# A change to a kernel

A Trainium2 kernel in raw Bass. Each change is traced through the code before it is run; then its result is given, and at the end why.

## The inputs

From the reference program:

~~~python
D_MODEL = 1024
BATCH = 1
SEQ = 256
DEPTH = 2
HEAD_DIM = 64
MOBA_HEADS = D_MODEL // (2 * HEAD_DIM)
NSA_HEADS = D_MODEL // (2 * HEAD_DIM)
NSA_KV_GROUPS = 2
NSA_HPG = NSA_HEADS // NSA_KV_GROUPS
MOBA_BLOCK = 256
MOBA_TOPK = 3
CMP_LEN = 32
CMP_STRIDE = 16
SLC_BLOCK = 64
SLC_TOPN = 16
WINDOW = 512
Q_CHUNK = 128
RMS_EPS = 1e-6
NEG = -1e9
FORCE_BONUS = 1e4
MOBA_W = MOBA_HEADS * HEAD_DIM
NSA_W = NSA_HEADS * HEAD_DIM
KV_W = NSA_KV_GROUPS * HEAD_DIM
SPLITS = [MOBA_W] * 4 + [NSA_W] + [KV_W] * 6 + [3 * NSA_HEADS] + [NSA_W]
D_IN = sum(SPLITS)
GRID_W = 64
NA_HEADS = 16
NA_HEAD_DIM = D_MODEL // NA_HEADS
NA_WIN_H = 8
NA_WIN_W = 16
MLA_HEADS = 16
MLA_Q_LORA = D_MODEL // 4
MLA_KV_LORA = D_MODEL // 8
MLA_NOPE = 64
MLA_ROPE = 32
MLA_V = 64
ROPE_THETA = 10000.0
Q_BLOCK = 128
FFN_DIM = 2816
N_EXPERTS = 8
TOP_K = 2
EXPERT_DIM = 1792
NORM_EPS = 1e-6
_drawn_inputs = setup_inputs
def setup_inputs(seed=0):
    out = dict(first_inputs(seed))
    for name, value in second_inputs(seed + 1).items():
        if name != "x":
            out[name + "_2"] = value
    return out
def setup_inputs(seed=0):
    import zlib
    import numpy as np
    out = dict(_drawn_inputs(seed))
    spreads = {}
    factors = {'pe_k': 8.0,
     'na_rpb_2': 8.0,
     'mla_q_norm_2': 8.0,
     'mla_kv_norm_2': 8.0,
     'final_norm_2': 5.639}
    for name, (base, spread) in spreads.items():
        noise = np.random.default_rng([zlib.crc32(name.encode()), seed]).standard_normal(out[name].shape)
        drawn = base * np.exp(spread * noise) if base else spread * noise
        out[name] = __import__('jax').numpy.asarray(drawn.astype(out[name].dtype))
    for name, factor in factors.items():
        out[name] = (out[name] * factor).astype(out[name].dtype)
    return out
~~~

## The kernel

This version passes the check below. Parts that the changes do not touch are left out, as marked.

~~~python
from contextlib import ExitStack
import numpy as np
import concourse.bass as bass
from concourse import mybir
F32 = mybir.dt.float32
F32R = mybir.dt.float32r
ALU = mybir.AluOpType
ACT = mybir.ActivationFunctionType
AX_X = mybir.AxisListType.X
P = 128
D = 1024
S = 256
MT = S // P
KT = D // P
HD = 64
STEP = 2048
RAW = 8
# ... lines 18 to 30 left out
PHASES = ["pre", "lay0", "lay1", "na", "ffn", "mla", "rt", "go"] + EXPERTS + ["more", "end"]
# ... lines 32 to 62 left out
def ada_steps(j):
    return [("ada", j, 0), ("ada", j, 1)]
def layer_steps(gates):
    place = [(6, 0, 0), (7, 0, 1), (8, 1, 0), (8, 1, 1), (9, 2, 0), (10, 2, 1), (10, 3, 0), (11, 3, 1),
             (12, 4, 0), (13, 4, 1), (13, 5, 0), (14, 5, 1)]
# ... lines 68 to 73 stand in the diff
    return out
def na_steps():
    halves = dict(zip(range(2, 14), (x for j in range(6) for x in ada_steps(j))))
# ... lines 77 to 82 left out
def ffn_steps():
    out, n = [], 0
    for s in range(FFN_SLOTS):
        out += [("w", n), ("w", n + 1)]
        n += 2
        if s >= 1:
            out += ada_steps(s - 1) + [("w", n)]
            n += 1
    return out + [("w", n)]
def mla_steps():
# ... lines 93 to 99 stand in the diff
    "ffn": ffn_steps(),
    "mla": mla_steps(),
}
STEPS.update({p: [("w", i) for i in range(3 * MOE_SLOTS)] for p in EXPERTS + ["more"]})
STEPS = {p: STEPS.get(p, []) for p in PHASES}
SPLITS = {p: sum(x[0] == "w" for x in STEPS[p]) for p in PHASES}
PARTS = {p: [x[1] for x in STEPS[p] if x[0] == "ada" and x[2] == 0] for p in PHASES}
# ... lines 107 to 137 left out
        for _ in range(reps):
# ... lines 139 to 151 left out
def raw_released(p, i):
    if STEPS[p][i][0] == "w":
        return "split_used", STEPS[p][i][1]
    return "raw_used", i
# ... lines 156 to 172 stand in the diff
    "bank7": {"lay": 1, "na": 1, "mla": 1},
    "brow": {"pre": 1, "lay": 1, "na": 1, "ffn": 2},
# ... lines 175 to 189 left out
    "consts": {"pre": 2},
    "counted": {"go": 1},
    "cout": {"lay": 2},
    "cout_used": {"lay": 2},
# ... lines 194 to 204 stand in the diff
    "g_tanh": {"lay": 1},
    "gg": {"lay": 1},
# ... lines 207 to 211 left out
    "hi": {"lay": 20, "na": 16, "ffn": 33, "mla": 9, "moe": 21, "more": 21},
    "k_sum": {"mla": 2},
# ... lines 214 to 220 stand in the diff
    "mean_x": {"lay0": 2, "lay1": 3, "na": 3, "ffn": 3, "mla": 3},
    "o_used": {"lay": 6, "na": 4, "mla": 4},
    "out_half": {"ffn": 1},
    "out_m0": {"lay": 1, "na": 1, "ffn": 1, "mla": 1},
    "over": {"go": 1},
    "par_in": {"pre": 1},
    "probs": {"lay": 48, "na": 32, "mla": 32},
    "probs_t": {"lay": 24, "na": 16, "mla": 16},
    "pt": {"lay": 24, "na": 16, "mla": 16},
# ... lines 230 to 236 stand in the diff
    "router": {"mla": 1, "rt": 1},
# ... lines 238 to 289 left out
class Signals:
    def __init__(self, nc, ctx):
        self.nc, self.ctx, self.sems, self.made = nc, ctx, {}, {}
    def sem(self, name):
        if name not in self.sems:
            self.sems[name] = self.ctx.enter_context(self.nc.semaphore(name))
        return self.sems[name]
# ... lines 297 to 308 left out
        self.sg = signals
        self.phase, self.rep = "pre", 0
        self.own, self.kept = {}, {}
    def enter(self, phase, rep=0):
        self.phase, self.rep = phase, rep
        self.own = self.kept[phase] = {}
    def resume(self, phase):
        self.phase, self.rep, self.own = phase, 0, self.kept[phase]
    def at(self, name, k, unit=1):
        v = self.sg.value(name, self.phase, self.rep, k)
        assert not isinstance(v, int) or v > 0, (name, self.phase, k, v)
        return self.sg.sem(name), v * unit
    def inc(self, name, unit=1):
        d = self.sg.made.setdefault(name, {})
        if not (isinstance(self.rep, int) and self.rep):
            d[self.phase] = d.get(self.phase, 0) + 1
        self.own[name] = self.own.get(name, 0) + 1
        return self.sg.sem(name), unit
    def last(self, name):
        return self.at(name, self.own[name])
def build(nc, dram):
    ctx = ExitStack()
    with ctx:
        at = [nc.sbuf_base + (-nc.sbuf_base) % 64]
# ... lines 333 to 339 left out
        raw = sb("raw", [P, RAW, STEP])
# ... lines 341 to 343 left out
        hh = sb("h_hi", [P, KT, S], F32R)
        hl = sb("h_lo", [P, KT, S], F32R)
# ... lines 346 to 348 left out
        acc = sb("acc", [P, 2, 512])
        brow = sb("brow", [1, D])
        par = sb("par", [P, dram["par"].shape[1]])
        cs = sb("cs", [P, 2, KT])
        modc = sb("modc", [P, 3, 16])
        ab = sb("ab", [P, 2, KT])
# ... lines 355 to 399 left out
        xn_l = nc.alloc_sbuf_tensor_at("xn_l", [P, MT, D], F32, offset=y_at)
# ... lines 401 to 436 left out
        row_no, before, token = rc[:, 0:S], rc[:, S:S + P], rc[:, S + P:S + P + MT]
# ... lines 438 to 461 left out
        PS = ctx.enter_context(nc.psum_tensor("PS", [P, 8, 512], F32))
# ... lines 463 to 484 left out
        LPS = [{}, {}]
# ... lines 486 to 496 left out
        sg = Signals(nc, ctx)
        x_rows = nc.dram_tensor("x_rows", (S, D), F32).ap()
        y_rows = nc.dram_tensor("y_rows", (1 + ROUNDS, P, D), F32).ap()
        settled = sg.sem("settled")
# ... lines 501 to 551 left out
        LAY_BANK = (0, 1, 2, 5, 6, 7) + (0, 1, 2, 0, 1, 2, 0, 1, 2, 0)
# ... lines 553 to 562 left out
        def _(sp):
            e = Count(sg)
            def stream(phase, rep, base, stride):
                for i in range(len(STEPS[phase])):
                    if RAW_NEED[phase][i] is not None:
                        sp.wait_ge(*e.at(*RAW_NEED[phase][i]))
# ... lines 569 to 577 stand in the diff
            for p in PHASES[:PHASES.index("more")]:
                if p == "pre":
                    e.enter(p)
                    sp.dma_start(par[:], dram["par"]).then_inc(*e.inc("par_in", 16))
                if p == "moe0":
# ... lines 583 to 600 left out
        def _(pool):
# ... lines 602 to 609 left out
            def mean(a, b, n, name):
# ... lines 611 to 613 left out
                pool.sem_inc(settled)
            def rstd(sq_wait, spans, sums="sq", done="rstd", name="mean_sq"):
                pool.wait_ge(*e.at(sums, sq_wait))
                pool.sem_inc(settled)
# ... lines 618 to 620 left out
            def rstd_halves(col, other, sums, done, name):
                pool.wait_ge(*e.at(sums, 2))
                pool.sem_inc(settled)
                mean(col, col + 1, D, name)
                pool.wait_ge(*e.at(sums, 3))
                pool.sem_inc(settled)
# ... lines 627 to 630 left out
                pool.sem_inc(settled)
                g.tensor_tensor(st[:, s_rs + col:s_rs + col + 1], st[:, s_ms + other:s_ms + other + 1],
                                st[:, s_half:s_half + 1], ALU.pow).then_inc(*e.inc(done))
            for name, n in (("x", MT), ("y", 1), ("split_used", SPL)):
                for _ in range(n):
                    g.memset(spare[:], 0.0).then_inc(*e.inc(name))
                    pool.wait_ge(*e.at(name, e.own[name]))
# ... lines 638 to 650 left out
            pool.wait_ge(*e.at("xn", 2))
# ... lines 652 to 706 left out
        def _(pe):
            t = nc.tensor
            e = Count(sg)
            def mm3(out, lhs, rhs, start, stop):
                t.matmul(out, lhs[0], rhs[0], start=start, stop=False, skip_group_check=True)
                t.matmul(out, lhs[0], rhs[1], start=False, stop=False, skip_group_check=True)
                return t.matmul(out, lhs[1], rhs[0], start=False, stop=stop, skip_group_check=True)
            def arrived(n):
                pe.wait_ge(*e.at("raw_used", STEP_OF_SPLIT[e.phase][n] + 1))
                return wh[:, SPL_AT[e.phase][n], :], wls[RAW_AT[e.phase][STEP_OF_SPLIT[e.phase][n]]]
            def keep_warm(n, bank):
                for _ in range(n):
                    t.matmul(PS[:, bank, :], ident, par[:, 0:512], start=True, stop=True)
            used = {}
            def bank_free(b):
                if used.get(b, 0):
                    pe.wait_ge(*e.at(f"bank{b}", used.get(b, 0)))
                used[b] = used.get(b, 0) + 1
            def tok_pieces(n, banks, width, first=True, fresh=False):
                for kh in range(2):
                    w = arrived(n + kh)
                    for ks in ((0, 1), (2, 3)) if fresh else ((0, 1, 2, 3),):
                        if fresh:
                            pe.wait_ge(*e.at("h", 2 * kh + ks[-1] // 2 + 1))
                        for m in range(MT):
                            if kh == 0 and ks[0] == 0 and first:
                                bank_free(banks[m])
                            for k in ks:
                                kt = kh * 4 + k
                                lhs = [a[:, kt, m * P:(m + 1) * P] for a in (hh, hl)]
                                rhs = [a[:, k * width:(k + 1) * width] for a in w]
                                last = mm3(PS[:, banks[m], 0:width], lhs, rhs, kt == 0, kt == KT - 1)
                                if m == MT - 1 and k == 3:
                                    last.then_inc(*e.inc("split_used"))
                                if k % 2 == 1:
                                    yield
            def feat_pieces(n, banks, order=(0, 1, 2, 3), fresh=False):
                for kh in range(2):
                    w = arrived(n + kh)
                    for ks in ((0, 1), (2, 3)) if fresh else ((0, 1, 2, 3),):
                        if fresh:
                            pe.wait_ge(*e.at("h", 2 * kh + ks[-1] // 2 + 1))
                        for i, f in enumerate(order):
# ... lines 750 to 752 left out
                            for k in ks:
                                kt = kh * 4 + k
                                lhs = [a[:, k * 512 + f * P:k * 512 + (f + 1) * P] for a in w]
                                last = mm3(PS[:, b, (i % 2) * S:(i % 2 + 1) * S], lhs, (hh[:, kt, :], hl[:, kt, :]),
                                           kt == 0 and i % 2 == 0, kt == KT - 1)
                            if i == 3 and ks[-1] == 3:
                                last.then_inc(*e.inc("split_used"))
                            yield
            def tok_slot(n, banks, width, first=True, fresh=False):
                for _ in tok_pieces(n, banks, width, first, fresh):
                    pass
            def feat_slot(n, banks, order=(0, 1, 2, 3), fresh=False):
                for _ in feat_pieces(n, banks, order, fresh):
                    pass
# ... lines 767 to 773 stand in the diff
                                        start=True, stop=True)
                else:
                    if j % 6 == 4:
                        pe.wait_ge(*e.at("brow", 0 if e.phase == "mla" else j // 6 + (e.phase != "lay0"), 16))
# ... lines 778 to 783 stand in the diff
                    for k in range(2):
# ... lines 785 to 789 left out
                pe.wait_ge(*e.at("xn", 1))
# ... lines 791 to 793 left out
                pe.wait_ge(*e.at("xn", 2))
# ... lines 795 to 798 left out
            def layer(l):
                e.resume("lay0") if l == 0 else e.enter("lay1")
                used.clear()
                LP = LPS[l]
# ... lines 803 to 811 left out
                def cmp2():
                    pe.wait_ge(*e.at("cmp_act", 1))
                    pe.sem_inc(settled)
# ... lines 815 to 882 left out
                def out_nsa():
                    for m in range(MT):
                        pe.wait_ge(*e.at("h", 5 + m))
                        for c in range(2):
# ... lines 887 to 890 left out
                            for k in range(4):
                                lhs = [a[:, 4 + k, m * P:(m + 1) * P] for a in (hh, hl)]
                                last = mm3(PS[:, b, :], lhs, [a[:, k * 512:(k + 1) * 512] for a in w], k == 0, False)
                                if m == 1 and k == 3:
                                    last.then_inc(*e.inc("split_used"))
                                if k % 2 == 1:
                                    yield
                def out_moba(m):
                    pe.wait_ge(*e.at("h", 7 + m))
                    for c in range(2):
# ... lines 901 to 904 left out
                        for k in range(4):
                            lhs = [a[:, k, m * P:(m + 1) * P] for a in (hh, hl)]
                            last = mm3(PS[:, PS_OUT[m] + c, :], lhs, [a[:, k * 512:(k + 1) * 512] for a in w],
                                       False, k == 3)
                        if m == 1:
# ... lines 910 to 926 stand in the diff
                fill, out = projections(), out_nsa()
                for i in range(LAY_TICKS):
                    if i == 15:
                        pe.wait_ge(*e.at(f"bank{LAY_BANK[10]}", lay_uses(10)))
                        pe.wait_ge(*e.at(f"bank{LAY_BANK[11]}", lay_uses(11)))
                    if i == 17:
                        pe.wait_ge(*e.at(f"bank{LAY_BANK[12]}", lay_uses(12)))
                        pe.wait_ge(*e.at(f"bank{LAY_BANK[13]}", lay_uses(13)))
                    if i + 1 < LAY_PAIRS:
# ... lines 936 to 942 stand in the diff
                    if i == 2:
# ... lines 944 to 987 left out
            def ffn():
                def down(s):
# ... lines 990 to 995 left out
                    for k, m, c in order:
                        lhs = [a[:, s % 2, k, m * P:(m + 1) * P] for a in (ah, al)]
# ... lines 998 to 1003 left out
                    last.then_inc(*e.inc("split_used"))
# ... lines 1005 to 1016 left out
            def expert(first=False):
                def up(s):
                    for kh in range(2):
# ... lines 1020 to 1026 left out
                        last.then_inc(*e.inc("split_used"))
# ... lines 1028 to 1034 left out
                def down(s):
# ... lines 1036 to 1044 left out
                    last.then_inc(*e.inc("split_used"))
# ... lines 1046 to 1070 left out
            def experts():
# ... lines 1072 to 1083 left out
                pe.wait_ge(*e.at("xn", 0))
# ... lines 1085 to 1098 left out
                with pe.Fori(0, MORE) as rep:
                    e.enter("more", rep)
                    with pe.If(count > rep):
                        expert()
                e.enter("end")
                t.matmul(PS[:, 3, 0:1], ident, ones[:, 0:1], start=True, stop=True).then_inc(*e.inc("downs_done"))
# ... lines 1105 to 1117 stand in the diff
                e.enter("na")
# ... lines 1119 to 1153 left out
                def out_piece(half, m, c):
# ... lines 1155 to 1157 left out
                    for k in range(4):
                        kt = 4 * half + k
                        lhs = [a[:, kt, m * P:(m + 1) * P] for a in (hh, hl)]
                        last = mm3(PS[:, 2 * m + c, :], lhs, [a[:, k * 512:(k + 1) * 512] for a in w],
                                   kt == 0, kt == KT - 1)
                        if k == 3 and m == 1:
                            last.then_inc(*e.inc("split_used"))
# ... lines 1165 to 1255 left out
            def latent():
                e.enter("mla")
                used.clear()
                def down():
                    for kh in range(2):
                        w = arrived(kh)
                        for ks in ((0, 1), (2, 3)) if kh == 0 else ((0, 1, 2, 3),):
                            pe.wait_ge(*e.at("h", 2 * kh + ks[-1] // 2 + 1))
                            for m in range(MT):
                                for k in ks:
                                    kt = kh * 4 + k
                                    lhs = [a[:, kt, m * P:(m + 1) * P] for a in (hh, hl)]
# ... lines 1268 to 1272 left out
                def q_sums(n):
                    w = arrived(n)
                    for j in range(4):
                        bank_free(j)
                        for a in range(2):
                            f = 2 * j + a
                            for k in range(2):
                                lhs = [x_[:, k * D + f * P:k * D + (f + 1) * P] for x_ in w]
# ... lines 1281 to 1284 left out
                def k_sums(half, banks):
                    w = arrived(3)
                    for i, b in enumerate(banks):
                        bank_free(b)
                        for a in range(2):
                            f = 4 * half + 2 * i + a
                            lhs = [x_[:, f * P:(f + 1) * P] for x_ in w]
                            last = mm3(PS[:, b, a * S:(a + 1) * S], lhs, (hh[:, 2, :], hl[:, 2, :]), a == 0, True)
                    last.then_inc(*e.inc("k_sum"))
                def v_sums(half, banks):
                    w = arrived(3)
                    for m, b in enumerate(banks):
                        bank_free(b)
                        lhs = [x_[:, 2, m * P:(m + 1) * P] for x_ in (hh, hl)]
# ... lines 1299 to 1333 left out
                def out_piece(half, m, c):
# ... lines 1335 to 1337 left out
                    for k in range(4):
                        kt = 4 * half + k
                        lhs = [a[:, kt, m * P:(m + 1) * P] for a in (hh, hl)]
# ... lines 1341 to 1436 left out
        def _(act):
# ... lines 1438 to 1440 left out
            def hi_to(n):
                for i in range(done[0], min(n, SPLITS[e.phase])):
                    step = STEP_OF_SPLIT[e.phase][i]
                    r = RAW_AT[e.phase][step]
                    act.wait_ge(*e.at(f"raw_in{r}", sum(q == r for q in RAW_AT[e.phase][:step + 1]), 16))
                    if SPL_NEED[e.phase][i] is not None:
                        act.wait_ge(*e.at(*SPL_NEED[e.phase][i]))
                    a.activation(wh[:, SPL_AT[e.phase][i], :], raws[r], ACT.Copy).then_inc(*e.inc("hi"))
                done[0] = max(done[0], min(n, SPLITS[e.phase]))
# ... lines 1450 to 1470 left out
            def h_hi():
                def scaled(b):
# ... lines 1473 to 1477 left out
                    for k in range(2):
                        kt = 2 * b + k
                        a.activation(hb[:, kt % 4, :], PS[:, 4 + b, k * S:(k + 1) * S], ACT.Identity,
                                     scale=ab[:, 0, kt:kt + 1], bias=ab[:, 1, kt:kt + 1]).then_inc(*e.inc("hb_act"))
                def hi(b):
                    a.activation(hh[:, 2 * b:2 * b + 2, :], hb[:, (2 * b) % 4:(2 * b) % 4 + 2, :],
                                 ACT.Copy).then_inc(*e.inc("h_hi"))
                act.wait_ge(*e.at("ab", 1))
                scaled(1)
                act.wait_ge(*e.at("hb", 1))
# ... lines 1488 to 1493 stand in the diff
                act.wait_ge(*e.at("hb_act", 4))
                hi(3)
                hi_to(LEAD)
            def get_brow(unit):
                act.dma_start(brow[:], dram["brow"][unit]).then_inc(*e.inc("brow", 16))
            def ada_out(j, buf):
                act.wait_ge(*e.at("ada_sum", PARTS[e.phase].index(j) + 1))
                j6 = j % 6
                if j6 < 4:
                    ins = a.activation(modc[:, buf, j6 * 4:j6 * 4 + 4], PS[:, 3, 0:4], ACT.Copy)
                else:
                    ins = a.activation(gate[buf][:, (j6 - 4) * 512:(j6 - 3) * 512], PS[:, 3, :], ACT.Copy)
                ins.then_inc(*e.inc("bank3"))
            def summed(n):
                act.wait_ge(*e.at("split_used", n + 2))
            def ffn():
                for s in range(FFN_SLOTS):
# ... lines 1511 to 1519 left out
                    for f in range(2):
                        q = 2 * s + f
                        act.wait_ge(*e.at(f"bank{gbank(q)}", uses_to(q)))
                        if s >= 2:
                            act.wait_ge(*e.at("split_used", ffn_down(s - 2) + 1))
# ... lines 1525 to 1553 left out
            def expert(block):
# ... lines 1555 to 1559 left out
                act.wait_ge(*e.at("split_used", 0))
# ... lines 1561 to 1610 left out
            e.enter("pre")
            get_brow(0)
            act.wait_ge(*e.at("par_in", 1, 16))
# ... lines 1614 to 1620 stand in the diff
                square(xn_l, m)
# ... lines 1622 to 1637 stand in the diff
                    e.resume("lay1")
                    squares_on(xn_l)
                    act.wait_ge(*e.at("y", 0))
                    act.dma_start(gpost[:], dram["gpost"][1]).then_inc(*e.inc("gpost", 16))
# ... lines 1642 to 1648 stand in the diff
                                           scale=table[:, f:f + 1])
                        if f % 2 == 1:
                            ins.then_inc(*e.inc(f"bank{b}"))
                def out_rows(s, dst):
                    for m in range(MT):
# ... lines 1654 to 1660 stand in the diff
                        b = LAY_BANK[1]
                        for g in range(2):
                            r = slice(g * HD, (g + 1) * HD)
# ... lines 1664 to 1697 left out
                def hi_part(n, half, m, bank):
                    act.wait_ge(*e.at("turned", 4 + n))
                    act.wait_ge(*e.at("split_used", 16))
                    a.activation(hh[:, 4 * half:4 * half + 4, m * P:(m + 1) * P],
                                 PS[:, bank, :].rearrange("p (k s) -> p k s", k=4), ACT.Copy).then_inc(*e.inc("h_hi"))
                def copy_pt(i):
                    n = 2 * PAIRS[i]["nk"]
                    act.wait_ge(*e.at("probs_t", i + 1))
# ... lines 1706 to 1712 stand in the diff
                if l == 0:
                    ada_out(4, 1)
                hi_to(8)
                slot(2)
                gl = vsw[:, :, 256:280]
                for m in range(MT):
                    act.wait_ge(*e.at(f"bank{LAY_BANK[4 + m]}", 1))
# ... lines 1720 to 1763 left out
                following, xn = (("lay1", xn_l), ("na", xn_n))[l]
                start(following)
                e.resume(f"lay{l}")
                for c, col in enumerate((3, 7)):
                    act.wait_ge(*e.at("split_used", 19 + c))
# ... lines 1769 to 1776 left out
            def neighbourhood():
# ... lines 1778 to 1783 left out
                def slot(s):
# ... lines 1785 to 1860 left out
            def latent():
# ... lines 1862 to 1918 left out
                for i in range(MLA_TICKS):
# ... lines 1920 to 1923 left out
                    if i == 0:
                        keys(1, (0, 1))
                        act.wait_ge(*e.at("split_used", 4))
# ... lines 1927 to 1942 left out
            def routing():
# ... lines 1944 to 1952 left out
                def normed(m):
                    act.wait_ge(*e.at("rstd", m + 1))
                    a.activation(xn_f[:, m, :], x[:, m, :], ACT.Copy,
                                 scale=st[:, s_rs + m:s_rs + m + 1]).then_inc(*e.inc("xn"))
                    act.wait_ge(*e.last("xn"))
# ... lines 1958 to 1985 left out
        def _(dve):
# ... lines 1987 to 1989 left out
            def link(ins):
                name = "dve" if e.phase != "end" else "dve_end"
                ins.then_inc(*e.inc(name))
                dve.wait_ge(*e.last(name))
            def raw_to(n):
                ph = e.phase
                for i in range(done[0], min(n, len(STEPS[ph]))):
                    step, r = STEPS[ph][i], RAW_AT[ph][i]
                    if step[0] == "w":
                        s = SPL_AT[ph][step[1]]
                        dve.wait_ge(*e.at("hi", step[1] + 1))
                        v.tensor_tensor(wls[r], raws[r], wh[:, s, :].bitcast(F32),
                                        ALU.subtract).then_inc(*e.inc("raw_used"))
                        dve.wait_ge(*e.last("raw_used"))
# ... lines 2004 to 2012 stand in the diff
                        for k in range(4):
                            kt = kh * 4 + k
                            w = raw[:, r, k * 512:(k + 1) * 512]
                            if kt == 0:
                                ins = v.tensor_scalar(dst, w, c[:, kt:kt + 1], None, ALU.mult)
                            else:
                                ins = v.scalar_tensor_tensor(out=dst, in0=w, scalar=c[:, kt:kt + 1], in1=dst,
                                                             op0=ALU.mult, op1=ALU.add)
                            if k < 3:
                                link(ins)
                            else:
                                ins.then_inc(*e.inc("raw_used"))
                                dve.wait_ge(*e.last("raw_used"))
                    done[0] = i + 1
            def split_to(n):
                ph = e.phase
                n = min(n, SPLITS[ph])
                raw_to(STEP_OF_SPLIT[ph][n - 1] + 1)
# ... lines 2031 to 2033 left out
            def normed(xn, m):
                dve.wait_ge(*e.at("rstd_x", m + 1))
                v.tensor_scalar(xn[:, m, :], x[:, m, :], st[:, s_rs + m:s_rs + m + 1], None,
                                ALU.mult).then_inc(*e.inc("xn"))
                dve.wait_ge(*e.last("xn"))
            def hand_on(following, xn=None):
                block = e.phase
                start(following)
                split_to(1)
# ... lines 2043 to 2049 stand in the diff
                    dve.wait_ge(*e.at("h_hi", b + 1))
                    v.tensor_tensor(hl[:, 2 * b:2 * b + 2, :], hb[:, (2 * b) % 4:(2 * b) % 4 + 2, :],
                                    hh[:, 2 * b:2 * b + 2, :].bitcast(F32), ALU.subtract).then_inc(*e.inc("h"))
                    dve.wait_ge(*e.last("h"))
                def scaled(b):
                    dve.wait_ge(*e.at("turned", b + 1))
                    for k in range(2):
                        kt = 2 * b + k
                        ins = v.tensor_scalar(hb[:, kt % 4, :], PS[:, 4 + b, k * S:(k + 1) * S],
                                              wa[:, kt:kt + 1], wb[:, kt:kt + 1], ALU.mult, ALU.add)
                        if k == 0:
                            link(ins)
                    ins.then_inc(*e.inc("hb"))
                    dve.wait_ge(*e.last("hb"))
# ... lines 2064 to 2072 stand in the diff
                if gpre is not None:
                    link(v.scalar_tensor_tensor(out=ab[:, 0, :], in0=modc[:, buf, 8:16], scalar=1.0, in1=gpre,
                                                op0=ALU.add, op1=ALU.mult))
                else:
                    link(v.tensor_scalar(ab[:, 0, :], modc[:, buf, 8:16], 1.0, None, ALU.add))
                v.tensor_copy(ab[:, 1, :], modc[:, buf, 0:8]).then_inc(*e.inc("ab"))
                dve.wait_ge(*e.last("ab"))
# ... lines 2080 to 2091 left out
            def ffn():
                for s in range(FFN_SLOTS):
                    n = ffn_up(s)
                    split_to(4 if s == 0 else n + 2 + LEAD)
                    dve.wait_ge(*e.at("split_used", n + 2))
# ... lines 2097 to 2168 left out
            def experts():
# ... lines 2170 to 2172 left out
                both = rank[:].rearrange("p m x -> p (m x)")
# ... lines 2174 to 2213 left out
                with dve.Fori(0, MORE) as rep:
                    start("more", rep)
                    with dve.If(count > rep):
                        expert()
                        dve.sem_inc(settled)
# ... lines 2219 to 2247 left out
            e.enter("pre")
            c2 = pcol("cc").rearrange("p (c k) -> p c k", c=2)
# ... lines 2250 to 2262 stand in the diff
                    done[0] = 0
                else:
# ... lines 2265 to 2275 stand in the diff
                if l == 1:
                    gate_post()
                def steps_to(kind, n, half=None):
                    step = ("w", n) if kind == "w" else ("ada", n + 6 * (l == 0), half)
                    raw_to(STEPS[e.phase].index(step) + 1)
                def logits(i):
# ... lines 2282 to 2286 left out
                    dve.sem_inc(settled)
# ... lines 2288 to 2293 left out
                def gate_of(m, c):
                    gates = vsw[:, m, 256:280].rearrange("p (h c) -> p h c", c=3)
# ... lines 2296 to 2349 left out
                def cmp_y(m):
# ... lines 2351 to 2353 left out
                    dst = tmpo[:] if m == 0 else y[:, 1, 512:1024]
# ... lines 2355 to 2397 left out
                def lo_part(n, half, m, bank):
                    dve.wait_ge(*e.at("h_hi", 4 + n))
                    cols = (slice(None), slice(4 * half, 4 * half + 4), slice(m * P, (m + 1) * P))
# ... lines 2401 to 2408 stand in the diff
                    link(v.tensor_copy(kk[0:HD, g:g + 4:3, :], src[:, :, 0:S:2]))
# ... lines 2410 to 2416 left out
                link(v.tensor_copy(kk[:, 2, 0:16], LP["pek"]))
                v.tensor_copy(kk[:, 5, 0:16], LP["pev"]).then_inc(*e.inc("kk"))
                dve.wait_ge(*e.last("kk"))
                split_to(8)
# ... lines 2421 to 2427 stand in the diff
                        logits(i + 1)
# ... lines 2429 to 2469 left out
                following, xn = (("lay1", xn_l), ("na", xn_n))[l]
                hand_on(following)
                halves = [slice(c * 512, (c + 1) * 512) for c in range(2)]
                for c in range(2):
                    dve.wait_ge(*e.at("split_used", 19 + c))
# ... lines 2475 to 2488 left out
            def neighbourhood():
# ... lines 2490 to 2492 left out
                def logits(i):
# ... lines 2494 to 2498 left out
                    dve.sem_inc(settled)
# ... lines 2500 to 2557 left out
            def latent():
# ... lines 2559 to 2562 left out
                own = lambda m: (slice(None), slice(0, 3), slice(m * P, (m + 1) * P))
# ... lines 2564 to 2709 left out
            for m in range(MT):
                other = r8[:, m].unsqueeze(1).broadcast_to([P, 8, 8])
                own = r8[:, m].unsqueeze(2).broadcast_to([P, 8, 8])
# ... lines 2713 to 2793 left out
def kernel(**inputs):
# ... lines 2795 to 2836 left out
    for l in range(2):
# ... lines 2838 to 2840 left out
        slots = [np.concatenate([part(0), part(1), part(2), part(4)], axis=1), q,
# ... lines 2842 to 2847 stand in the diff
        emit(f"lay{l}", blocks, units[0:2] if l == 0 else units[2:3])
# ... lines 2849 to 2917 left out
~~~

## The check

Each version is built for the chip and then run in the instruction-level simulator with its race detector on. The run must end, and the outputs must be finite and agree with the reference within bounds. A version can fail by a data race, a semaphore race, a deadlock, NaN or inf, wrong values, a read of memory that it has not written, or a refusal by the build. The simulator fills memory that was never written with NaN and refuses most reads of bytes that still belong to an earlier tile.

## Change 1, to the kernel above

~~~diff
--- before.py
+++ after.py
@@ -68,6 +68,8 @@
     out = []
     for n in range(20):
         out.append(("w", n))
+        if gates and n == 1:
+            out += ada_steps(1) + ada_steps(3)
         if gates and n in (2, 3, 4, 5):
             out.append(("ada", 4 + (n - 2) // 2, n % 2))
         out += [("ada", j + 6 * gates, half) for after, j, half in place if after == n]
@@ -93,7 +95,7 @@
     out = [("w", n) for n in range(9)]
     return out[:7] + ada_steps(10) + ada_steps(11) + out[7:]
 STEPS = {
-    "pre": [x for j in range(4) for x in ada_steps(j)],
+    "pre": ada_steps(0) + ada_steps(2),
     "lay0": layer_steps(True),
     "lay1": layer_steps(False),
     "na": na_steps(),
@@ -156,17 +158,17 @@
 RAW_AT, RAW_NEED = ring_plan(RAW, {p: len(STEPS[p]) for p in PHASES}, raw_released, widened)
 SPL_AT, SPL_NEED = ring_plan(SPL, SPLITS, lambda p, i: ("split_used", i))
 COUNTS = {
-    "ab": {"lay": 1, "na": 1, "ffn": 1, "mla": 2},
+    "ab": {"lay0": 2, "lay1": 1, "na": 1, "ffn": 1, "mla": 2},
     "act": {"ffn": 22},
     "act_hi": {"ffn": 22, "moe": 7, "more": 7},
     "act_lo": {"moe": 7, "more": 7},
     "act_tok": {"moe": 7, "more": 7},
     "act_turned": {"moe": 7, "more": 7},
-    "ada_sum": {"pre": 4, "lay0": 8, "lay1": 6, "na": 6, "ffn": 10, "mla": 2},
+    "ada_sum": {"pre": 2, "lay0": 10, "lay1": 6, "na": 6, "ffn": 10, "mla": 2},
     "bank0": {"lay": 5, "na": 3, "ffn": 8, "mla": 3},
     "bank1": {"lay": 4, "na": 3, "ffn": 7, "mla": 3},
     "bank2": {"lay": 4, "na": 3, "ffn": 7, "mla": 3},
-    "bank3": {"pre": 4, "lay0": 8, "lay1": 6, "na": 6, "ffn": 10, "mla": 5},
+    "bank3": {"pre": 2, "lay0": 10, "lay1": 6, "na": 6, "ffn": 10, "mla": 5},
     "bank4": {"mla": 1},
     "bank5": {"lay": 1, "na": 1, "mla": 1},
     "bank6": {"lay": 1, "na": 1, "mla": 1},
@@ -194,11 +196,12 @@
     "cprobs": {"lay": 2},
     "cprobs_t": {"lay": 1},
     "cpt": {"lay": 1},
+    "cs_set": {"pre": 1},
     "cs_tanh": {"pre": 1},
     "cscores": {"lay": 1},
     "down_m0": {"mla": 1},
     "downs_done": {"end": 1},
-    "dve": {"pre": 26, "lay0": 94, "lay1": 82, "na": 47, "ffn": 89, "mla": 41, "rt": 10, "go": 23, "moe0": 11, "moe1": 7, "moe2": 7, "moe3": 7, "moe4": 7, "moe5": 7, "moe6": 7, "moe7": 7, "more": 7},
+    "dve": {"pre": 7, "lay0": 107, "lay1": 82, "na": 47, "ffn": 89, "mla": 41, "rt": 10, "go": 23, "moe0": 11, "moe1": 7, "moe2": 7, "moe3": 7, "moe4": 7, "moe5": 7, "moe6": 7, "moe7": 7, "more": 7},
     "dve_end": {"end": 22},
     "final": {"end": 3},
     "fnorm": {"rt": 1},
@@ -214,7 +217,7 @@
     "kk": {"lay": 1},
     "kr": {"mla": 2},
     "kr_set": {"mla": 2},
-    "lc_in": {"pre": 1},
+    "lc_in": {"lay0": 1},
     "logits": {"lay": 48, "na": 32, "mla": 16},
     "mc": {"mla": 1},
     "mean_sq": {"lay": 3, "mla": 4, "rt": 2, "end": 3},
@@ -230,7 +233,7 @@
     "pv": {"lay": 24, "na": 16, "mla": 16},
     "q_sum": {"mla": 6},
     "ranked": {"go": 1},
-    "raw_used": {"pre": 8, "lay0": 36, "lay1": 32, "na": 28, "ffn": 53, "mla": 13, "moe": 21, "more": 21},
+    "raw_used": {"pre": 4, "lay0": 40, "lay1": 32, "na": 28, "ffn": 53, "mla": 13, "moe": 21, "more": 21},
     "rc": {"rt": 1},
     "rexp": {"go": 1},
     "rmax": {"go": 1},
@@ -569,9 +572,9 @@
                     r = RAW_AT[phase][i]
                     src = rep * stride + base + i if not isinstance(rep, int) else base + i
                     sp.dma_start(raws[r], dram["ws"][src]).then_inc(*e.inc(f"raw_in{r}", 16))
-                    if phase == "pre" and i == 3:
+                    if phase == "pre" and i == 1:
                         sp.dma_start(x[:], dram["x"]).then_inc(*e.inc("x_in", 16))
-                    if phase == "pre" and i == len(STEPS[phase]) - 1:
+                    if phase == "lay0" and i == 5:
                         sp.dma_start(lc[:], dram["lc"]).then_inc(*e.inc("lc_in", 16))
             base = 0
             first = None
@@ -767,7 +770,7 @@
             def ada(j):
                 pe.wait_ge(*e.at("raw_used", [i for i, s in enumerate(STEPS[e.phase]) if s == ("ada", j, 1)][0] + 1))
                 bank_free(3)
-                a = acc[:, j % 2, :]
+                a = acc[:, PARTS[e.phase].index(j) % 2, :]
                 if j % 6 < 4:
                     for c in range(4):
                         last = t.matmul(PS[:, 3, c:c + 1], a[:, c * P:(c + 1) * P], ones[:, 0:1],
@@ -778,6 +781,20 @@
                     t.matmul(PS[:, 3, :], ones[:], a, start=True, stop=False)
                     c = (j % 6 - 4) * 512
                     last = t.matmul(PS[:, 3, :], ones[0:1, :], brow[0:1, c:c + 512], start=False, stop=True)
+                last.then_inc(*e.inc("ada_sum"))
+            def ada_direct(j):
+                bank_free(3)
+                for kh in range(2):
+                    i = STEPS[e.phase].index(("ada", j, kh))
+                    r = RAW_AT[e.phase][i]
+                    pe.wait_ge(*e.at(f"raw_in{r}", sum(q == r for q in RAW_AT[e.phase][:i + 1]), 16))
+                    if kh == 0:
+                        pe.wait_ge(*e.at("cs_set", 1))
+                    for c in range(4):
+                        for k in range(4):
+                            last = t.matmul(PS[:, 3, c:c + 1], raw[:, r, k * 512 + c * P:k * 512 + (c + 1) * P],
+                                            cs[:, 0, kh * 4 + k:kh * 4 + k + 1], start=kh == 0 and c == 0 and k == 0,
+                                            stop=kh == 1 and k == 3, skip_group_check=True)
                 last.then_inc(*e.inc("ada_sum"))
             def turn(src, banks_free=4, first=0, second=0, bank=0):
                 def part(b, m):
@@ -910,17 +927,38 @@
                             last.then_inc(*e.inc("split_used"))
                     if m == 0:
                         last.then_inc(*e.inc("out_m0"))
+                def first_half(n):
+                    kh, slot = divmod(n, 2)
+                    w, banks = arrived(n), LAY_BANK[2 * slot:2 * slot + 2]
+                    for ks in ((0, 1, 2, 3),) if slot else ((0, 1), (2, 3)):
+                        if slot == 0:
+                            pe.wait_ge(*e.at("h", 2 * kh + ks[-1] // 2 + 1))
+                        for f in range(4):
+                            b = banks[f // 2]
+                            if kh == 0 and ks[0] == 0 and f % 2 == 0:
+                                bank_free(b)
+                            for k in ks:
+                                kt = kh * 4 + k
+                                lhs = [a[:, k * 512 + f * P:k * 512 + (f + 1) * P] for a in w]
+                                last = mm3(PS[:, b, (f % 2) * S:(f % 2 + 1) * S], lhs, (hh[:, kt, :], hl[:, kt, :]),
+                                           kt == 0 and f % 2 == 0, kt == KT - 1)
+                    last.then_inc(*e.inc("split_used"))
                 if l == 1:
                     turn(xn_l, first=4)
                 keep_warm(2, 0)
-                feat_slot(0, LAY_BANK[0:2], fresh=True)
-                feat_slot(2, LAY_BANK[2:4])
+                first_half(0)
+                first_half(1)
+                if l == 0:
+                    ada(1)
+                    ada(3)
+                first_half(2)
+                first_half(3)
                 if l == 0:
                     ada(4)
                 tok_slot(4, LAY_BANK[4:6], 280)
                 if l == 0:
                     ada(5)
-                pe.wait_ge(*e.at("lc_in", 0, 16))
+                pe.wait_ge(*e.at("lc_in", 1 - l, 16))
                 for b in LAY_BANK[1:6]:
                     pe.wait_ge(*e.at(f"bank{b}", 1))
                 scores(0)
@@ -936,7 +974,7 @@
                         scores(i + 1)
                     if i == 0:
                         if l == 0:
-                            pe.wait_ge(*e.at("bank3", 2))
+                            pe.wait_ge(*e.at("bank3", 4))
                         cmp1()
                     if i in (2, 5):
                         pe.wait_ge(*e.at("bank3", used[3]))
@@ -1105,13 +1143,11 @@
             e.enter("pre")
             pe.wait_ge(*e.at("par_in", 1, 16))
             pe.wait_ge(*e.at("consts", 2))
-            for j in range(2):
-                ada(j)
+            keep_warm(5, 4)
+            ada(0)
+            ada_direct(2)
             e.enter("lay0")
             turn(xn_l)
-            e.resume("pre")
-            for j in range(2, 4):
-                ada(j)
             for l in range(2):
                 layer(l)
             def neighbourhood():
@@ -1488,6 +1524,11 @@
                 hi(0)
                 act.wait_ge(*e.at("hb_act", 2))
                 hi(1)
+                if e.phase == "lay0":
+                    hi_to(2)
+                    ada_out(1, 1)
+                    ada_out(3, 1)
+                    act.wait_ge(*e.at("ab", 2))
                 scaled(3)
                 act.wait_ge(*e.at("hb", 2))
                 hi(2)
@@ -1614,7 +1655,6 @@
             act.wait_ge(*e.at("consts", 2))
             c2 = pcol("cc").rearrange("p (c k) -> p c k", c=2)
             a.activation(cs[:], c2, ACT.Tanh, scale=0.5).then_inc(*e.inc("cs_tanh"))
-            ada_out(0, 1)
             act.wait_ge(*e.at("x_in", 1, 16))
             e.enter("lay0")
             for m in range(MT):
@@ -1622,16 +1662,10 @@
             act.wait_ge(*e.at("y", 0))
             act.dma_start(gpost[:], dram["gpost"][0]).then_inc(*e.inc("gpost", 16))
             e.resume("pre")
-            ada_out(1, 1)
+            ada_out(0, 1)
+            ada_out(2, 1)
             e.resume("lay0")
             hi_to(1)
-            e.resume("pre")
-            ada_out(2, 1)
-            e.resume("lay0")
-            hi_to(2)
-            e.resume("pre")
-            ada_out(3, 1)
-            e.resume("lay0")
             def layer(l):
                 unit = 6 if l == 0 else 0
                 if l == 1:
@@ -1642,7 +1676,7 @@
                     get_brow(2)
                 h_hi()
                 def scaled_q(s, dst, table):
-                    act.wait_ge(*e.at("lc_in", 0, 16))
+                    act.wait_ge(*e.at("lc_in", 1 - l, 16))
                     for f in range(4):
                         b = LAY_BANK[2 * s + f // 2]
                         ins = a.activation(dst[:, f, :], PS[:, b, (f % 2) * S:(f % 2 + 1) * S], ACT.Identity,
@@ -1654,7 +1688,7 @@
                         b = LAY_BANK[2 * s + m]
                         a.activation(dst[:, m, :], PS[:, b, 0:dst.shape[2]], ACT.Copy).then_inc(*e.inc(f"bank{b}"))
                 def slot(s):
-                    summed(2 * s)
+                    summed(2 * s if s else 1)
                     if s == 0:
                         if l == 0:
                             act.wait_ge(*e.at("zeros", 0))
@@ -1706,7 +1740,7 @@
                     if i >= 2:
                         act.wait_ge(*e.at("pv", i - 1))
                     a.activation(ptp[:, i % 2, 0:n], PS[:, PS_PT, 0:n], ACT.Copy).then_inc(*e.inc("pt"))
-                hi_to(5)
+                hi_to(6)
                 slot(0)
                 hi_to(7)
                 slot(1)
@@ -2004,9 +2038,9 @@
                     elif step[0] == "ada":
                         _, j, kh = step
                         dve.wait_ge(*e.at(f"raw_in{r}", sum(q == r for q in RAW_AT[ph][:i + 1]), 16))
-                        dst = acc[:, j % 2, :]
+                        q = PARTS[ph].index(j)
+                        dst = acc[:, q % 2, :]
                         if kh == 0:
-                            q = PARTS[ph].index(j)
                             if q >= 2:
                                 dve.wait_ge(*e.at("ada_sum", q - 1))
                         c = cs[:, 0 if ph in ("pre", "lay0") else 1, :]
@@ -2043,7 +2077,7 @@
                 if xn is not None:
                     normed(xn, 0)
                 e.resume(block)
-            def norm(xn, wa, wb):
+            def norm(xn, wa, wb, between=None):
                 if e.phase != "lay0":
                     normed(xn, 1)
                 def lo(b):
@@ -2064,9 +2098,20 @@
                 scaled(0)
                 lo(0)
                 lo(1)
+                if between is not None:
+                    between()
                 scaled(2)
                 lo(2)
                 lo(3)
+            def make_ab_half(half, buf, bcol, gpre):
+                both = lambda a: a.rearrange("p (a k) -> p a k", a=2)[:, :, 4 * half:4 * half + 4]
+                own, k = both(modc[:, buf, :]), slice(4 * half, 4 * half + 4)
+                dve.wait_ge(*e.at("bank3", 2 * half))
+                link(v.tensor_tensor(own, own, both(bcol), ALU.add))
+                link(v.scalar_tensor_tensor(out=ab[:, 0, k], in0=own[:, 1], scalar=1.0, in1=gpre[:, k],
+                                            op0=ALU.add, op1=ALU.mult))
+                v.tensor_copy(ab[:, 1, k], own[:, 0]).then_inc(*e.inc("ab"))
+                dve.wait_ge(*e.last("ab"))
             def make_ab(buf, bcol, gpre=None):
                 dve.wait_ge(*e.at("bank3", 0))
                 link(v.tensor_tensor(modc[:, buf, :], modc[:, buf, :], bcol, ALU.add))
@@ -2250,13 +2295,17 @@
             dve.wait_ge(*e.at("cs_tanh", 1))
             dve.wait_ge(*e.at("consts", 2))
             link(v.scalar_tensor_tensor(out=cs[:], in0=cs[:], scalar=1.0, in1=c2, op0=ALU.add, op1=ALU.mult))
-            link(v.tensor_scalar(cs[:], cs[:], 0.5, None, ALU.mult))
-            raw_to(5)
+            v.tensor_scalar(cs[:], cs[:], 0.5, None, ALU.mult).then_inc(*e.inc("cs_set"))
+            dve.wait_ge(*e.last("cs_set"))
+            raw_to(2)
             e.enter("lay0")
             for m in range(MT):
                 normed(xn_l, m)
             e.resume("pre")
-            raw_to(99)
+            dve.wait_ge(*e.at("ada_sum", 2))
+            for _ in range(2):
+                e.inc("raw_used")
+                dve.sem_inc(sg.sem("raw_used"))
             def layer(l):
                 if l == 0:
                     e.resume("lay0")
@@ -2265,11 +2314,18 @@
                     e.resume("lay1")
                 split_to(1)
                 LP = LPS[l]
-                make_ab(1, LP["bcol"], LP["gpre"])
-                norm(xn_l, ab[:, 0, :], ab[:, 1, :])
+                def second_features():
+                    raw_to(STEPS["lay0"].index(("ada", 3, 1)) + 1)
+                    make_ab_half(1, 1, LP["bcol"], LP["gpre"])
+                if l == 0:
+                    make_ab_half(0, 1, LP["bcol"], LP["gpre"])
+                    norm(xn_l, ab[:, 0, :], ab[:, 1, :], second_features)
+                else:
+                    make_ab(1, LP["bcol"], LP["gpre"])
+                    norm(xn_l, ab[:, 0, :], ab[:, 1, :])
                 def gate_post():
                     if l == 0:
-                        dve.wait_ge(*e.at("bank3", 2))
+                        dve.wait_ge(*e.at("bank3", 4))
                     dve.wait_ge(*e.at("gpost", 1, 16))
                     v.tensor_tensor(gate[0][:], gate[1][:], gpost[:], ALU.mult).then_inc(*e.inc("gg"))
                     dve.wait_ge(*e.last("gg"))
@@ -2401,8 +2457,8 @@
                     v.tensor_tensor(hl[cols], PS[:, bank, :].rearrange("p (k s) -> p k s", k=4),
                                     hh[cols].bitcast(F32), ALU.subtract).then_inc(*e.inc("h"))
                     dve.wait_ge(*e.last("h"))
-                split_to(5)
-                dve.wait_ge(*e.at("split_used", 2))
+                split_to(6)
+                dve.wait_ge(*e.at("split_used", 3))
                 b = LAY_BANK[0]
                 for g in range(2):
                     src = PS[g * HD:(g + 1) * HD, b, :].rearrange("p (w s) -> p w s", w=2)
@@ -2421,7 +2477,7 @@
                 dve.wait_ge(*e.at("g_tanh", 1))
                 gl = vsw[:, :, 256:280]
                 link(v.tensor_scalar(gl, gl, 0.5, 0.5, ALU.mult, ALU.add))
-                dve.wait_ge(*e.at("lc_in", 0, 16))
+                dve.wait_ge(*e.at("lc_in", 1 - l, 16))
                 logits(0)
                 for i in range(LAY_TICKS):
                     if i + 1 < LAY_PAIRS:
@@ -2842,6 +2898,7 @@
                  np.concatenate([part(3), part(5), w[:, 3328:3352]], axis=1), w[:, 3352:3864],
                  w[:, 0:512], w[:, 512:1024], w[:, 1024:1536], w[:, 1536:2048]]
         blocks = [b for s in slots for b in halves(s)]
+        blocks[1:3] = blocks[2:0:-1]
         out = [halves(a["w_out"][l][:, c:c + 512]) for c in (0, 512)]
         blocks += [out[c][half] for half in (1, 0) for c in range(2)]
         cks.append(np.stack([ktiles(a[n][l]).reshape(P, 16, HD) for n in ("w_ck1", "w_cv1")], axis=2).reshape(P, -1))
~~~

### Trace

1. Hunks in order.
 - `layer_steps`/`STEPS`: ada 1 and 3 move from pre to lay0 after w1; pre keeps ada 0 and 2.
 - `COUNTS`: ab, ada_sum, bank3, cs_set, dve, lc_in, raw_used.
 - SP: x DMA after pre step 1; lc DMA after lay0 step 5.
 - PE: `acc` indexed by PARTS; new `ada_direct` (raw, cs, bank 3); `first_half` (banks 0, 1, 2, 5); waits on lc_in and bank3; `keep_warm(5, 4)`.
 - ACT: `ada_out` moves, `hi_to(2)`, `ab` 2, slot waits, `hi_to(6)`.
 - DVE: acc index, `between`, `make_ab_half`, cs_set, two bare raw_used increments, `split_to(6)`, split_used 3.
 - Host: blocks 1 and 2 swap.

2. Step lists. pre is ada 0.0, 0.1, 2.0, 2.1, so raw_used 4 and ada_sum 2. lay0 is w0, w1, ada 1.0, 1.1, 3.0, 3.1, w2, ada 4.0, w3, ada 4.1, w4, ada 5.0, w5, ada 5.1 and so on. Its total is 20 + 4 + 4 + 12 = 40, with PARTS [1, 3, 4, 5, 6, ..., 11], ten entries. raw_used 40, ada_sum 10 and bank3 10 agree. In pre, raw_to(2) gives two raw_used and the loop of `e.inc` with `sem_inc` gives two: 4.

3. `ada_direct(2)`: do four columns accumulate properly in one bank? Only c=0, k=0, kh=0 has start. It clears the bits of bank 3, so columns 1 to 3 overwrite at their first matmul and then add, which the Trainium skill's PSUM page allows for disjoint columns. Operands are fp32 SBUF, [128,128] by [128,1]. raw_in and cs_set are both waited for; bank_free(3) waits for `ada_out(0, 1)`. Closed.

4. Are raw slots 2 and 3 released too early? DVE waits for ada_sum 2, set by the last matmul, before `dve.sem_inc`. The preceding raw_to waited for its own last raw_used, so the bare increments follow the completed one. Closed.

5. Start-up cycle? ACT does squares, then ada_out(0) and ada_out(2). PE ada(0) needs raw_used 2; ada_direct needs bank3 1; DVE reaches raw_used 2 before normed. The squares need x_in, issued at step 1. No cycle.

6. `make_ab_half`: half 0 takes modc columns 0:4 and 8:12, which are ada 0 and 2, behind bank3 base 2. Half 1 takes 4:8 and 12:16, ada 1 and 3, behind two lay0 increments. The features are kt 0..3 and 4..7, matching scaled(0), scaled(1) and scaled(2), scaled(3). ACT waits for ab 2 before scaled(3). Closed.

7. Middle of lay0. DVE's `between` runs raw_to(6): w1 needs hi 2, which ACT issues after hi(1); h_hi 2 lets lo(1) finish first. PE does first_half(0) at h 1 and 2, first_half(1) at raw_used 2, ada(1) at raw_used 4, ada(3) at raw_used 6 and bank3 1. ACT ada_out(1) and ada_out(3) give bank3 2, then DVE gives ab 2. ada(4) waits for bank3 2, ada(5) for 3; scores and gate_post wait for 4. No cycle.

8. Bank 5 is rewritten by first_half(1); has scaled(1) read it? first_half(0) waits for h 2, which needs h_hi 2, behind hb_act 2. Closed. Bank 3 in ada(1) has no bank_free wait after `used.clear()`, but h 1 follows make_ab_half(0), which waited for ada_out(2). Closed. acc slot 0 for ada 1 was last read by ada(0), covered by DVE's ada_sum 2.

9. Weight order: divmod(n, 2) gives (kh, slot) = (0,0), (0,1), (1,0), (1,1); the swapped blocks are slot0 kh0, slot1 kh0, slot0 kh1, slot1 kh1. They match for both layers. Slot 0 is complete at split_used 3: `summed(1)` waits for 3 and DVE waits for 3. Slot 1 waits for 4. w5 is lay0 step 12, whose ring predecessor is step 4, already consumed, so `split_to(6)` closes.

10. lc_in: lay0 waits for 1; lay1 waits for base plus 0, which is also 1. Closed.

11. The `dve` counts. Each ada half has k < 3 linked, three links. Old pre: 8 × 3 + 2 for cs = 26, as declared. New pre: 2 × 3 + 1 = 7, as declared. Old lay0 minus old lay1 is 12, the four extra gate halves times 3, so this arithmetic holds. For new lay0, four more halves add 12: 94 + 12 = 106. The old make_ab with gpre had two links (tensor_tensor and scalar_tensor_tensor). It is replaced by two calls of make_ab_half, each with two links, a net of +2. The total is 108, but the table says "lay0": 107. Is another link removed in lay0? The remaining DVE hunks there alter only waits (`bank3` 4, `split_used` 3, `lc_in`), the `acc` index and `split_to(6)`, which changes when steps are done but not how many. scaled(0) and scaled(2) keep one link each. The mismatch stands.

12. Consequence. `Count.inc` records increments in `sg.made[name][phase]`, while `at` takes bases from the table through `value`. The printed lines never read `made`. A record by phase that skips repetitions has the shape of a comparison with COUNTS, and such a comparison would stop the build with 108 against 107. Without it, lay1's base would be one low. The first lay1 `link` would wait for a value already reached before its own instruction completed. A DVE read after that write would then be unordered, since the Trainium skill says the DRAIN does not make a same-engine read-after-write safe. Neither branch passes.

13. Weighing. Synchronisation and arithmetic of the new path close: the riskiest access, bank 3 in `ada(1)`, is closed by the h wait. The one certain fault is the declared dve count, met on every schedule. The forecast is that the build's own count check refuses the kernel, with a DVE data race in lay1 as the alternative if no such check exists.

Verdict before the run: the build refuses it (chance of passing: 12 in 100).

### Result

The version failed with a data race.

~~~text
RaceCondition: Single-core race (core 0)
READ(modc_61) without proper synchronization with prior op WRITE(modc_61) which is DVE instruction #300, but this READ is only synchronized with DVE instructions through #299.
Prior Instruction I-12950 : DVE TensorTensor wait:S[bank3]>=12 out=[dt.float32@modc_61_set+16:[[48, 128], [1, 16]]] in=[dt.float32@modc_61_set+16:[[48, 128], [1, 16]], dt.float32@par_59_set+448:[[771, 128], [1, 16]]] op=AluOpType.add  update:S[dve]++1
Current Instruction I-12952 : DVE TensorScalarPtr wait:S[dve]>=115 out=[dt.float32@ab_62_set:[[16, 128], [1, 8]]] in=[dt.float32@modc_61_set+24:[[48, 128], [1, 8]], 1, dt.float32@par_59_set+440:[[771, 128], [1, 8]]] op0=AluOpType.add reverse0=False op1=AluOpType.mult reverse1=False apply_transpose=False is_tensor_scalar_addr=False is_scalar_tensor_tensor=True is_tensor_tensor_scan=False negate_second_output=False  update:S[dve]++1
~~~

## Trying a fix

Step 11 found this fault and step 12's second branch describes it. Bases 7 and 107 turn I-12952's first-link wait into `S[dve]>=115`, but 7 + 108 is reached before I-12950 completes; its `modc_61` write, #300, stays uncovered. The `"lay0": 107` entry must become 108.

~~~diff
--- before.py
+++ after.py
@@ -202,5 +202,5 @@
     "down_m0": {"mla": 1},
     "downs_done": {"end": 1},
-    "dve": {"pre": 7, "lay0": 107, "lay1": 82, "na": 47, "ffn": 89, "mla": 41, "rt": 10, "go": 23, "moe0": 11, "moe1": 7, "moe2": 7, "moe3": 7, "moe4": 7, "moe5": 7, "moe6": 7, "moe7": 7, "more": 7},
+    "dve": {"pre": 7, "lay0": 108, "lay1": 82, "na": 47, "ffn": 89, "mla": 41, "rt": 10, "go": 23, "moe0": 11, "moe1": 7, "moe2": 7, "moe3": 7, "moe4": 7, "moe5": 7, "moe6": 7, "moe7": 7, "more": 7},
     "dve_end": {"end": 22},
     "final": {"end": 3},
~~~

With 108 declared, the first lay1 link waits for 7 + 108 + 1 = 116, which only its own instruction supplies, and every later `dve` base moves up with it. The other changed counts agree with the increments in the printed code. No instruction or memory is added. What remains is a fault in left-out code, such as an alias of `lc` or the host's order of units, or a later race that this one hid. Chance of passing: 88 in 100.

The patched version passed the check.

The run confirms `"lay0": 108`: the check passes with that one table entry changed, though the patched version was not run on a chip. The patch cures the fault, since the first lay1 `link` now waits for its own instruction. It gives up no overlap and no part of the change, and the printed code shows no other entry to mend. The forecast's possible later faults in left-out code did not appear.

## Why change 1 failed

The deciding rule is on the Trainium skill's VectorE page: the DRAIN does not make a same-engine read-after-write safe without a semaphore. Before the change the declared 94 matched the links of lay0, so the same `link` protected this pair. In the failing version the two instructions are adjacent on DVE with only an ineffective wait between them, so a chip could read stale values too (not run).

The trace in hindsight. Step 11 found the cause, and step 12 worked out the mechanism. The error is in how steps 12 and 13 chose between outcomes. From `d[self.phase] = d.get(self.phase, 0) + 1` step 12 inferred "the shape of a comparison with COUNTS", and step 13 called it "the build's own count check". No printed line compares `made` with the table. The only check shown on this path is `assert not isinstance(v, int) or v > 0`, which a base one too low still satisfies. The printed `at` and `link`, with `value` (left out) read as adding up the table's earlier totals, already gave a wait value that fell short, and thus the race. The message's `S[dve]>=115`, which is 7 + 107 + 1, bears that reading out. That should have ranked first, with a refusal as the alternative. The result shows that no count comparison stopped this version before the simulator reported the race.

The counts of step 2 and the 108 of step 11 stand on recount, and the patched version passed with them. Step 7 is wrong in one detail: on PE the wait for bank3 4 stands before `cmp1()`, after `scores(0)` and `scores(1)`, so those two do not wait for it. This has no part in the fault. The trace named no second fault, and the run of the patched version showed none.

To carry over. When a change splits or moves helpers in a kernel whose later semaphore waits take their base from a hand-kept table, recount each phase's increments. If the total is too low, compute the next phase's first wait value. A dependent pair that only this wait orders is then a race, unless a line that is shown compares the counts and stops the build first. If the total is too high, look for a wait that cannot be met.
